# A change to a kernel

A Trainium2 kernel in raw Bass. Each change is traced through the code before it is run; then its result is given, and at the end why.

## The inputs

From the reference program:

~~~python
D_MODEL = 1024
BATCH = 1
SEQ = 512
DEPTH = 2
GRID_W = 64
CTX_LEN = 256
N_MIXERS = 2
NORM_EPS = 1e-6
MLA_HEADS = 8
QK_NOPE = 128
QK_ROPE = 64
V_DIM = 128
Q_LORA = 256
KV_LORA = 128
MLA_WIDTH = MLA_HEADS * V_DIM
MLA_IN_WIDTH = Q_LORA + KV_LORA + QK_ROPE + MLA_WIDTH
ROPE_AXIS_DIM = QK_ROPE // 2
ROPE_THETA = 10000.0
Q_BLOCK = 128
FOURIER_WIDTH = D_MODEL
FOURIER_GROUPS = 8
FOURIER_GROUP_DIM = FOURIER_WIDTH // FOURIER_GROUPS
N_MLA_LAYERS = (DEPTH + 1) // 2
N_FOURIER_LAYERS = DEPTH // 2
ADA_STD = 0.5 * D_MODEL ** -0.5
DEPTH_2 = 1
MOBA_HEADS = 8
MOBA_HEAD_DIM = 64
MOBA_BLOCK = 256
MOBA_TOPK = 3
MOBA_Q_CHUNK = 32
GLA_HEADS = 4
GLA_DK = D_MODEL // 2 // GLA_HEADS
GLA_DV = D_MODEL // GLA_HEADS
GLA_GATE_RANK = 16
GLA_GATE_TAU = 16.0
GLA_CHUNK = 64
T5_BUCKETS = 32
T5_MAX_DIST = 128
D_FF = 4 * D_MODEL
EPS = 1e-6
MOBA_WIDTH = MOBA_HEADS * MOBA_HEAD_DIM
GLA_K_WIDTH = GLA_HEADS * GLA_DK
GLA_V_WIDTH = GLA_HEADS * GLA_DV
D_IN = sum(IN_SPLIT_SIZES)
def setup_inputs(seed=0):
    out = dict(first_inputs(seed))
    for name, value in second_inputs(seed + 1).items():
        if name != "x":
            out[name + "_2"] = value
    return out
def setup_inputs(seed=0):
    import zlib
    import numpy as np
    out = dict(_drawn_inputs(seed))
    spreads = {}
    factors = {'ctx': 7.263,
     'norm_g': 8.0,
     'b_ada': 3.451,
     'mla_g_qa': 8.0,
     'mla_g_kva': 8.0,
     'moba_q_norm_g_2': 8.0,
     'moba_k_norm_g_2': 8.0,
     'gla_gate_bias_2': 4.037,
     'gla_out_norm_g_2': 3.493,
     't5_bias_2': 3.232}
    for name, (base, spread) in spreads.items():
        noise = np.random.default_rng([zlib.crc32(name.encode()), seed]).standard_normal(out[name].shape)
        drawn = base * np.exp(spread * noise) if base else spread * noise
        out[name] = jnp.asarray(drawn.astype(out[name].dtype))
    for name, factor in factors.items():
        out[name] = (out[name] * factor).astype(out[name].dtype)
    return out
~~~

## The kernel

This version passes the check below. Parts that the changes do not touch are left out, as marked.

~~~python
import math
from contextlib import ExitStack
import numpy as np
import concourse.bass as bass
from concourse import mybir
P = 128
T = 512
TC = 256
TK = T + TC
D = 1024
KC = D // P
TT = T // P
# ... lines 13 to 16 left out
ROPE = 64
# ... lines 18 to 35 left out
A0, G1, HD, MO, FG, FZ, FO, MV, MQ, BM, GK, GG, BG, WO, FF = (
    0, 4, 12, 20, 28, 36, 44, 52, 56, 72, 76, 100, 108, 116, 124)
VECS = [("c", 8), ("c_ctx", 8), ("norm_g", 16), ("b_ada", 48), ("final_g", 8), ("norm1", 8), ("norm2", 8),
        ("g_qa", 2), ("g_kva", 1), ("gate_bias", 4), ("out_norm", 2), ("q_norm", 1), ("k_norm", 1)]
ROW = {}
for _n, _r in VECS:
    ROW[_n] = sum(r for _, r in VECS[:len(ROW)])
# ... lines 43 to 95 left out
def build(nc, d):
# ... lines 97 to 101 left out
    with ctx:
# ... lines 103 to 116 left out
        SG = at("gated", 120, [P, KC, T])
# ... lines 118 to 155 left out
        CQ = at("cq", 136, [P, 2, T])
        CK = at("ckv", 140, [P, TK])
        KP = at("kp", 143, [ROPE, TK])
        RQ = at("cq_rstd", 146, [P, T])
        RKV = at("ckv_rstd", 148, [P, TK])
        CQH, CQL = at("cq_hi", 168, [P, 2, T], f32r), at("cq_lo", 172, [P, 2, T], f32r)
        CKH, CKL = at("ckv_hi", 176, [P, TK], f32r), at("ckv_lo", 179, [P, TK], f32r)
        KPH, KPL = at("kp_hi", 182, [ROPE, TK], f32r), at("kp_lo", 185, [ROPE, TK], f32r)
# ... lines 164 to 210 left out
        def bank(b, n=T, o=0):
            return PB[:, b * T + o:b * T + o + n]
# ... lines 213 to 219 left out
        tile_done = sem("tile_done")
# ... lines 221 to 244 left out
        a_raw = sem("a0_copied")
# ... lines 246 to 248 left out
        a_n = sem("a0_normed")
        a_hi, a_lo = sem("a0_hi"), sem("a0_lo")
# ... lines 251 to 256 left out
        def so_far(n, k):
            return {"acc": KC + 2, "ss": 1, "sqrt": 1, "rstd": 1}.get(k, KC) * n
# ... lines 259 to 296 left out
        def tile_no(t0, i, j, per=4):
            return t0 + j if i is None else per * i + (t0 + j)
# ... lines 299 to 303 left out
        def unit_no(j, u):
            return units.index((j, u)) + 1
        def unit_mm_no(j, u):
            return sum(1 for x in units[:unit_no(j, u)] if x[1] < 5)
        @block.sync
        def _(sp):
            def ada_weights(q):
                return d["w_ada"][q // 6, :, (q % 6) * T:(q % 6 + 1) * T].rearrange("(k p) n -> p k n", p=P)
            sp.dma_start(IDENT[:], d["identity"]).then_inc(s_const, 16)
            sp.dma_start(XTOK[:], d["x"].rearrange("(m p) n -> p m n", p=P)).then_inc(s_x, 16)
            for name, rows in VECS:
                src = d[name]
                if name in ("q_norm", "k_norm"):
                    for n in range(2):
                        sp.dma_start(VROWS[ROW[name]:ROW[name] + 1, n * MD:(n + 1) * MD], src).then_inc(s_vec, 16)
                else:
                    sp.dma_start(VROWS[ROW[name]:ROW[name] + rows, :], src).then_inc(s_vec, 16)
            for q in range(2):
                sp.dma_start(AD[q][:], ada_weights(q)).then_inc(s_adaw[q], 16)
            sp.dma_start(CTOK[:], d["ctx"].rearrange("(m p) n -> p m n", p=P)).then_inc(s_ctx, 16)
            sp.dma_start(T5[:], d["t5_bias_2"]).then_inc(s_t5, 16)
            sp.dma_start(HOT[:], d["bucket_hot"]).then_inc(s_t5, 16)
            sp.dma_start(MROW[:], d["mask_row"]).then_inc(s_t5, 16)
            sp.dma_start(COS[:], d["rope_cos"]).then_inc(s_rope, 16)
            sp.dma_start(SIN[:], d["rope_sin"]).then_inc(s_rope, 16)
            sp.dma_start(HSPREAD[:], d["head_spread"]).then_inc(s_mask, 16)
            sp.dma_start(HPICK[:], d["head_pick"]).then_inc(s_mask, 16)
            def load_tile(t0, i, j, src, k, per=4):
                if t0 or j >= 2:
                    sp.wait_ge(lo_done, tile_no(t0 - 1, i, j, per))
                sp.dma_start(RAW[:, j % 2, :].rearrange("p (k n) -> p k n", k=k), src.rearrange("(k p) n -> p k n", p=P))\
                    .then_inc(raw_full[j % 2], 16)
            def load(t0, n, w, c0):
                if n == 1:
                    for j in range(4):
                        load_tile(t0, None, j, w[:, c0 + j * P:c0 + (j + 1) * P], KC)
                else:
                    with sp.Fori(0, n) as i:
                        for j in range(4):
                            load_tile(t0, i, j, w[:, bass.ds(4 * P * i + (c0 + j * P), P)], KC)
            for q in range(2, 4):
                for j in range(2 * q - 4, 2 * q - 2):
                    load_tile(A0, None, j, d["mla_w_in"][:, j * P:(j + 1) * P], KC)
                sp.wait_ge(ada_mm, q - 1)
                sp.dma_start(AD[q % 2][:], ada_weights(q)).then_inc(s_adaw[q % 2], 16)
            sp.wait_ge(bias_row, 1)
            sp.dma_start(toep.ap(), BROW[:].unsqueeze(1).to_broadcast([MH, P, TOEP])).then_inc(bias_out, 16)
            sp.wait_ge(u0_lo, KC)
            def gate_tile(r):
                c0 = QL + KVL + ROPE + r * P
                load_tile(G1 + r - r % 4, None, r % 4, d["mla_w_in"][:, c0:c0 + P], KC)
# ... lines 355 to 365 stand in the diff
                    gate_tile(r + 1)
            gate_tile(7)
            def head_weights(i):
                for j in range(4):
                    sp.wait_ge(lo_done, tile_no(HD - 1, i, j))
                    h = 4 * i + j
                    sp.dma_start(RAW[:, j % 2, 2 * 192:2 * 192 + 256], d["mla_w_kvup"][:, bass.ds(256 * i * 4 + 256 * j, 256)])\
                        .then_inc(kv_raw, 16)
                    sp.wait_ge(kv_raw, 16 * h + 16)
                    sp.dma_start(RAW[:, j % 2, 0:2 * 192].rearrange("p (k n) -> p k n", k=2),
                                 d["mla_w_qup"][:, bass.ds(192 * i * 4 + 192 * j, 192)].rearrange("(k p) n -> p k n", p=P))\
                        .then_inc(raw_full[j % 2], 16)
            with sp.Fori(0, 2) as i:
                head_weights(i)
            load(MO, 2, d["mla_w_out"], 0)
            sp.wait_ge(o_lo, HEADS)
            for r in range(6, 8):
                sp.dma_start(AB[r % 2][:], ada_weights(4 + r)).then_inc(s_adaw[r % 2], 16)
            sp.dma_start(CDR[:], d["dft_dim"]).then_inc(s_dft, 16)
            for m in range(4):
                sp.dma_start(DFR[:, 2 * m:2 * m + 2, :], d["dft_tok"][m].rearrange("(k p) n -> p k n", p=P)).then_inc(s_dft, 16)
            load(FG, 2, d["fno_w_in"], D)
            load(FZ, 2, d["fno_w_in"], 0)
            load(FO, 2, d["fno_w_out"], 0)
            w = d["w_in_2"]
            mw, kw, vw = MH * MD, GH * DK, GH * DV
            sp.wait_ge(f_lo, KC)
            sp.wait_ge(bias_out, 16)
            sp.dma_start(BIAS[:], bass.AP(toep, P - 1, [[TOEP - 1, P], [P * TOEP, MH], [1, T]])).then_inc(s_bias, 16)
            load(MV, 1, w, 2 * mw)
            with sp.Fori(0, 2) as i:
                for j in range(4):
                    load_tile(MQ, i, j, w[:, bass.ds(2 * P * i + (mw * (j // 2) + P * (j % 2)), P)], KC, 8)
                for j in range(4):
                    load_tile(MQ + 4, i, j, w[:, bass.ds(4 * P * i + (3 * mw + 2 * kw + vw + RANK + vw + P * j), P)], KC, 8)
            for j in range(4):
                load_tile(BM, None, j, d["w_branch_moba_2"][:, 2 * P * j:2 * P * (j + 1)], 4)
            sp.wait_ge(o_lo, HEADS + MH)
            sp.dma_start(CMASK[:], d["chunk_causal"]).then_inc(s_mask, 16)
            low = 3 * mw + 2 * kw + vw
            sp.dma_start(LWR[:], w[:, low:low + P].rearrange("(k p) n -> p k n", p=P)).then_inc(s_low, 16)
            sp.dma_start(GUP[:], d["gla_gate_up_2"]).then_inc(s_low, 16)
            with sp.Fori(0, 2) as i:
                for j in range(4):
                    load_tile(GK, i, j, w[:, bass.ds(2 * P * i + (3 * mw + kw * (j // 2) + P * (j % 2)), P)], KC, 12)
                for j in range(4):
                    load_tile(GK + 4, i, j, w[:, bass.ds(2 * DV * i + (3 * mw + 2 * kw + P * j), P)], KC, 12)
                for j in range(4):
                    load_tile(GK + 8, i, j, w[:, bass.ds(2 * DV * i + (low + RANK + P * j), P)], KC, 12)
            load(GG, 2, w, low + RANK + vw + D)
            load(BG, 2, d["w_branch_gla_2"], 0)
# ... lines 417 to 433 left out
        def _(pool):
            def split_lo(t0, i, j, per=4):
                pool.wait_ge(hi_done, tile_no(t0 + 1, i, j, per))
# ... lines 437 to 447 left out
            for j in range(4):
                pool.wait_ge(a_raw, j + 1)
                split_lo(G1, None, j)
            with pool.Fori(0, 2) as i:
                for j in range(4):
                    split_lo(G1 + 4, i, j)
# ... lines 454 to 522 left out
                quarter(i)
            quarter(None)
        @block.scalar
        def _(act):
            def split_hi(t0, i, j, per=4):
                act.wait_ge(raw_full[j % 2], raw_count(t0, i, j, per))
                act.activation(WH[:, j, :], RAW[:, j % 2, :], ACT.Copy).then_inc(hi_done, 1)
            act.wait_ge(cols_done, 1)
            for n in range(2):
                act.activation(CACT[:, :, n], COLS[:, 8 * n:8 * n + 8], ACT.Silu).then_inc(cact_done, 1)
            act.wait_ge(s_x, 16)
            for m in range(TT):
                if m >= 1:
                    act.wait_ge(row_ss, m)
                act.activation(JUNK[:], XTOK[:, m, :], ACT.Square, accum_out=RSC[:, m:m + 1]).then_inc(row_ss, 1)
            act.wait_ge(row_ss, TT)
            act.wait_ge(ones_set, 3)
            act.activation(RSC[:, 0:TT], RSC[:, 0:TT], ACT.Sqrt, scale=1.0 / D, bias=EPST[:]).then_inc(row_ss, 1)
            for c in range(KC):
                act.wait_ge(x_t, c + 1)
                act.activation(HT[:, c, :], bank(c % 4), ACT.Copy).then_inc(x_copied, 1)
            def ada_row_copy(q):
                act.wait_ge(ada_mm, q + 1)
                act.activation(AROW[:, q, :], bank(6)[0:2, :], ACT.Copy).then_inc(ada_row, 1)
            split_hi(A0, None, 0)
            split_hi(A0, None, 1)
            ada_row_copy(0)
            act.wait_ge(s_ctx, 16)
            for m in range(TC // P):
                act.wait_ge(row_ss, TT + 1 + m)
                act.activation(JUNK[:], CTOK[:, m, :], ACT.Square, accum_out=RSC[:, TT + m:TT + m + 1]).then_inc(row_ss, 1)
            act.wait_ge(row_ss, 7)
            act.activation(RSC[:, TT:6], RSC[:, TT:6], ACT.Sqrt, scale=1.0 / D, bias=EPST[:]).then_inc(row_ss, 1)
            split_hi(A0, None, 2)
            split_hi(A0, None, 3)
            for q in range(1, 4):
                ada_row_copy(q)
            act.wait_ge(mod_done, 1)
            for c in range(KC):
                act.activation(UH[:, c, :], XN[:, c, :], ACT.Identity, scale=MULL[0][:, c:c + 1], bias=ADAL[0][:, c:c + 1]).then_inc(u0_hi, 1)
            for c in range(KC):
                act.wait_ge(u0_e, KC + c + 1)
                act.activation(UCH[:, c, :], E[:, c % 2, 0:TC], ACT.Copy).then_inc(u0_hi, 1)
            for j in range(4):
                act.wait_ge(tile_done, j + 1)
                if j < 2:
                    act.activation(CQ[:, j, :], bank(j), ACT.Copy).then_inc(a_raw, 1)
                    act.activation(SQ[:, j, :], bank(j), ACT.Square).then_inc(a_sq, 1)
                elif j == 2:
                    act.wait_ge(a_ss, 2)
                    act.activation(CK[:, 0:TC], bank(4, TC), ACT.Copy)
                    act.activation(SQ[:, 1, 0:TC], bank(4, TC), ACT.Square).then_inc(a_sq, 1)
# ... lines 575 to 581 stand in the diff
            act.activation(RQ[:], bank(6), ACT.Sqrt, scale=1.0 / QL, bias=EPST[:]).then_inc(a_sqrt, 1)
# ... lines 583 to 600 stand in the diff
                    if u == 5:
                        act.wait_ge(tile_done, tile_no(HD + 1, i, j))
                    elif u != 1:
                        act.wait_ge(un_mm, (UPR - 4) * i + unit_mm_no(j, u))
                    if u == 0:
                        act.activation(QNH[:, par, :], bank(0), ACT.Copy).then_inc(un_hi, 1)
                    elif u == 1:
                        act.wait_ge(un_e, 4 * i + (j + 1))
                        act.activation(QPH[:, par, :], QPF[:], ACT.Copy).then_inc(un_hi, 1)
                    elif u == 2:
                        act.activation(KNH[par][:, TC:TK], bank(0), ACT.Copy).then_inc(un_hi, 1)
                    elif u == 3:
                        act.activation(KNH[par][:, 0:TC], bank(0, TC), ACT.Copy).then_inc(un_hi, 1)
                    elif u == 4:
                        act.activation(VAH[:, 0:4, :], bank(0), ACT.Copy).then_inc(un_hi, 1)
                    else:
                        act.activation(VAH[:, 4:6, :], bank(0, TC), ACT.Copy).then_inc(un_hi, 1)
                def exps(j, q):
                    n = 16 * i + (4 * j + q)
                    act.wait_ge(s_max, n + 1)
                    act.activation(PA[:, q % 2, :], PB[:, (4 + 2 * (q % 2)) * T:(4 + 2 * (q % 2)) * T + TK], ACT.Exp, scale=MLA_SCALE,
                                   bias=NMAX[:, q % 2:q % 2 + 1], accum_out=PSUM_[:, q % 2:q % 2 + 1]).then_inc(s_exp, 1)
                def turned(j, q):
                    n = 16 * i + (4 * j + q)
                    act.wait_ge(t_mm, n + 1)
                    act.activation(PTH[:, :, q * P:(q + 1) * P], PB[:, 2 * T:2 * T + TK].rearrange("p (k n) -> p k n", n=P),
                                   ACT.Copy).then_inc(t_hi, 1)
                def rope_raw(j):
                    act.wait_ge(un_mm, (UPR - 4) * i + unit_mm_no(j, 1))
                    act.activation(QPR[:], bank(0)[0:ROPE, :], ACT.Copy).then_inc(un_raw, 1)
                def output(j):
                    act.wait_ge(o_e, 4 * i + (j + 1))
                    act.activation(UH[:, 4 * i + j, :], E[:, 1, :], ACT.Copy).then_inc(o_hi, 1)
                rope_raw(0)
                unit(0, 1)
                unit(0, 0)
                unit(0, 2)
                unit(0, 3)
                exps(0, 0)
                exps(0, 1)
                for j in range(4):
                    nxt = j < 3
                    if nxt:
                        rope_raw(j + 1)
                        unit(j + 1, 1)
                    if j:
                        output(j - 1)
                    if nxt:
                        unit(j + 1, 0)
                    turned(j, 0)
                    if nxt:
# ... lines 652 to 665 left out
                    split_hi(HD + 4, i, j)
                output(3)
            def square_steps(n, t0):
                with act.Fori(0, 2) as i:
                    for j in range(4):
# ... lines 671 to 674 left out
                        split_hi(t0 + 4, i, j)
# ... lines 676 to 686 left out
            with act.Fori(0, 2) as i:
                for j in range(4):
                    act.wait_ge(tile_done, tile_no(FG + 1, i, j))
                    act.activation(SG[:, 4 * i + j, :], bank(j), ACT.Silu)
                    split_hi(FG + 4, i, j)
            with act.Fori(0, 2) as i:
                def z_in(j):
                    act.wait_ge(tile_done, tile_no(FZ + 1, i, j))
# ... lines 695 to 697 left out
                    split_hi(FZ + 4, i, j)
# ... lines 699 to 718 left out
            fg = ROW["final_g"]
            with act.Fori(0, 2) as i:
                for j in range(4):
# ... lines 722 to 730 left out
                    split_hi(FO + 4, i, j)
# ... lines 732 to 737 left out
            for m in range(TT):
                act.wait_ge(tile_done, MV + m + 1)
                act.activation(VH[:, m, :], bank(m), ACT.Copy).then_inc(v_hi, 1)
            for j in range(4):
                split_hi(MQ, None, j)
            with act.Fori(0, 2) as i:
                def gate(j, b):
                    act.wait_ge(tile_done, tile_no(MQ + 5, i, j, 8))
                    act.activation(MX[:, 4 * i + j, :], bank(b), ACT.Copy).then_inc(gm_s, 1)
                    split_hi(MQ + 8, i, j, 8)
                act.wait_ge(o_lo, 4 * i + HEADS)
                for j in range(4):
                    act.wait_ge(tile_done, tile_no(MQ + 1, i, j, 8))
# ... lines 751 to 753 left out
                    split_hi(MQ + 4, i, j, 8)
# ... lines 755 to 796 left out
            for j in range(4):
                act.wait_ge(tile_done, BM + j + 1)
                split_hi(GK, None, j)
# ... lines 800 to 802 left out
            gb = ROW["gate_bias"]
# ... lines 804 to 810 left out
            with act.Fori(0, 2) as i:
                for j in range(4):
                    act.wait_ge(tile_done, tile_no(GK + 1, i, j, 12))
                    act.activation(GQK[:, j, :], bank(j), ACT.Copy).then_inc(g_raw, 1)
                    split_hi(GK + 4, i, j, 12)
# ... lines 816 to 844 left out
                def out_gate(j, b):
                    act.wait_ge(tile_done, tile_no(GK + 9, i, j, 12))
                    act.activation(SG[:, 4 * i + j, :], bank(b), ACT.Copy).then_inc(y_s, 1)
                    split_hi(GK + 12, i, j, 12)
                def root_silu(hh):
# ... lines 850 to 854 left out
                    act.activation(SG[:, bass.ds(4 * i + 2 * hh, 2), :], SG[:, bass.ds(4 * i + 2 * hh, 2), :], ACT.Silu).then_inc(g_si, 1)
# ... lines 856 to 858 left out
                for hh in range(2):
                    for m in range(TT):
                        if m % 2:
                            act.wait_ge(tile_done, tile_no(GK + 4 + 2 * hh, i, m // 2 + 1, 12))
# ... lines 863 to 865 left out
                    for j in range(2 * hh, 2 * hh + 2):
                        split_hi(GK + 8, i, j, 12)
# ... lines 868 to 881 left out
            for c in range(KC):
                act.wait_ge(y_e, c + 1)
                act.activation(YH[:, c, :], SG[:, c, :], ACT.Copy).then_inc(y_hi, 1)
            with act.Fori(0, 2) as i:
                for j in range(4):
                    act.wait_ge(tile_done, tile_no(GG + 1, i, j))
                    act.activation(GSIG[:, 4 * i + j, :], bank(j), ACT.Sigmoid).then_inc(gg_s, 1)
                    split_hi(GG + 4, i, j)
            with act.Fori(0, 2) as i:
                for j in range(4):
                    c = 4 * i + j
                    act.wait_ge(tile_done, tile_no(BG + 1, i, j))
                    split_hi(BG + 4, i, j)
                    act.wait_ge(x_e, c + 1)
                    act.activation(UH[:, c, :], E[:, j % 2, :], ACT.Copy).then_inc(x_hi, 1)
            with act.Fori(0, 2) as i:
                for j in range(4):
# ... lines 899 to 902 left out
                    act.activation(YH[:, c, :], HT[:, c, :], ACT.Copy, scale=COLS[:, bass.ds(4 * i + (ROW["norm2"] + j), 1)])\
                        .then_inc(norm["hi"], 1)
                    split_hi(WO + 4, i, j)
            root(2, 4)
            def quarter(i):
                t0 = FF + 48 * (i is None)
                at8 = lambda k: 24 + k if i is None else 8 * i + k
                for b in range(8):
                    j = b % 4
                    act.wait_ge(tile_done, tile_no(t0 + (b // 4) * 4 + 1, i, j, 16))
# ... lines 913 to 915 left out
                    split_hi(t0 + (b // 4) * 4 + 4, i, j, 16)
# ... lines 917 to 919 left out
                for b in range(8 if i is not None else 4):
                    j = b % 4
                    act.wait_ge(tile_done, tile_no(t0 + 8 + (b // 4) * 4 + 1, i, j, 16))
                    split_hi(t0 + (b // 4) * 4 + 12, i, j, 16)
# ... lines 924 to 930 left out
        def _(v):
# ... lines 932 to 954 left out
                v.tensor_scalar(CTOK[:, m, :], CTOK[:, m, :], RSC[:, TT + m:TT + m + 1], None, ALU.mult).then_inc(x_scaled, 1)
            v.wait_ge(bias_mm, 1)
            v.wait_ge(s_t5, 48)
            v.tensor_tensor(BROW[:], PB[0:MH, 4 * T:4 * T + TOEP], MROW[:], ALU.add).then_inc(bias_row, 1)
            b0 = ROW["b_ada"]
            v.wait_ge(ada_t, 4)
            mod = bank(7, 32).rearrange("p (c n) -> p c n", n=2)
            v.tensor_tensor(ADAL[0][:, 0:16], mod[:, 0:16, 0], COLS[:, b0:b0 + 16], ALU.add)
            link(v.tensor_tensor(ADAC[:], mod[:, 0:16, 1], COLS[:, b0:b0 + 16], ALU.add))
            g0 = ROW["norm_g"]
            v.scalar_tensor_tensor(MULL[0][:], ADAL[0][:, 8:16], 1.0, COLS[:, g0:g0 + 8], ALU.add, ALU.mult)
            v.scalar_tensor_tensor(MULC[:], ADAC[:, 8:16], 1.0, COLS[:, g0:g0 + 8], ALU.add, ALU.mult).then_inc(mod_done, 1)
            v.wait_ge(mod_done, 1)
            v.wait_ge(xn_done, KC)
            for n in range(2 * KC + 1):
                if n < 2 * KC:
                    c, lat = n % KC, n < KC
                    mul, add = (MULL[0], ADAL[0]) if lat else (MULC, ADAC)
                    if not lat:
                        v.wait_ge(xn_t, c + 1)
                    if n >= 2:
                        v.wait_ge(u0_lo, n - 1)
                    v.tensor_scalar(E[:, n % 2, 0:T if lat else TC], XN[:, c, :] if lat else bank(4 + c % 2, TC),
                                    mul[:, c:c + 1], add[:, c:c + 1], ALU.mult, ALU.add).then_inc(u0_e, 1)
                if n >= 1:
                    m = n - 1
                    c, lat = m % KC, m < KC
                    hi, lo = (UH, UL) if lat else (UCH, UCL)
                    v.wait_ge(u0_e, n)
                    v.wait_ge(u0_hi, n)
                    v.tensor_tensor(lo[:, c, :], E[:, m % 2, 0:T if lat else TC], f(hi[:, c, :]), ALU.subtract).then_inc(u0_lo, 1)
            swap = [16 + x for x in range(16)] + list(range(16))
            def rotate(out, src, tmp):
                v.tensor_tensor(out, src, COS[:], ALU.mult)
                link(v.stream_shuffle(tmp, src, swap))
                link(v.tensor_tensor(tmp, tmp, SIN[:], ALU.mult))
                return v.tensor_tensor(out, out, tmp, ALU.add)
            link(v.tensor_scalar(QGAIN[:], COLS[:, ROW["q_norm"]:ROW["q_norm"] + 1], MD ** -0.5, None, ALU.mult))
            def modulation(r):
                v.wait_ge(s_adaw[r % 2], 16 * (2 + r // 2 + 1))
                if r >= 3:
                    v.wait_ge(ada_mm, 4 + r - 2)
                acc, w = AACC[r % 3][:], AD[0] if r == 1 else AB[r % 2]
                link(v.tensor_scalar(acc, w[:, 0, :], CACT[:, 0, 0:1], None, ALU.mult))
                for k in range(1, KC):
                    ins = v.scalar_tensor_tensor(acc, w[:, k, :], CACT[:, k, 0:1], acc, ALU.mult, ALU.add)
                    if k < KC - 1:
                        link(ins)
                ins.then_inc(ada_used, 1)
            for r in range(3):
                modulation(r)
# ... lines 1006 to 1024 stand in the diff
            link(v.tensor_tensor(ADAL[1][:, 0:16], mod[:, 8:24, 0], COLS[:, b0 + 24:b0 + 40], ALU.add))
            link(v.scalar_tensor_tensor(MULL[1][:], ADAL[1][:, 8:16], 1.0, COLS[:, g0 + 8:g0 + 16], ALU.add, ALU.mult))
            with v.Fori(0, 2) as i:
                steps.loop(i, 4 * 10)
                def unit(j, u):
                    par = j % 2
                    v.wait_ge(un_hi, UPR * i + unit_no(j, u))
                    if u == 0:
                        v.tensor_tensor(QNL[:, par, :], bank(0), f(QNH[:, par, :]), ALU.subtract).then_inc(un_lo, 1)
                    elif u == 1:
                        v.tensor_tensor(QPL[:, par, :], QPF[:], f(QPH[:, par, :]), ALU.subtract).then_inc(un_lo, 1)
                    elif u == 2:
                        v.tensor_tensor(KNL[par][:, TC:TK], bank(0), f(KNH[par][:, TC:TK]), ALU.subtract).then_inc(un_lo, 1)
                    elif u == 3:
                        v.tensor_tensor(KNL[par][:, 0:TC], bank(0, TC), f(KNH[par][:, 0:TC]), ALU.subtract).then_inc(un_lo, 1)
                    else:
                        blocks, n = (slice(0, 4), T) if u == 4 else (slice(4, 6), TC)
                        v.tensor_tensor(VAL[:, blocks, :], bank(0, n).rearrange("p (k n) -> p k n", n=P), f(VAH[:, blocks, :]), ALU.subtract)\
                            .then_inc(un_lo, 1)
                def scale(j, q):
                    n, par = 16 * i + (4 * j + q), q % 2
                    v.wait_ge(s_exp, n + 1)
                    link(v.reciprocal(PSUM_[:, 2 + par:3 + par], PSUM_[:, par:par + 1]))
                    v.tensor_scalar(PA[:, par, :], PA[:, par, :], PSUM_[:, 2 + par:3 + par], None, ALU.mult).then_inc(s_scaled, 1)
                def turned(j, q):
                    n = 16 * i + (4 * j + q)
                    v.wait_ge(t_hi, n + 1)
                    v.tensor_tensor(PTL[:, :, q * P:(q + 1) * P], PB[:, 2 * T:2 * T + TK].rearrange("p (k n) -> p k n", n=P),
                                    f(PTH[:, :, q * P:(q + 1) * P]), ALU.subtract).then_inc(t_lo, 1)
                def top(j, q):
                    n, par = 16 * i + (4 * j + q), q % 2
                    v.wait_ge(s_mm, n + 1)
                    link(v.reduce_max(NMAX[:, 2 + par:3 + par], PB[:, (4 + 2 * par) * T:(4 + 2 * par) * T + TK], AX))
                    v.tensor_scalar(NMAX[:, par:par + 1], NMAX[:, 2 + par:3 + par], -MLA_SCALE, None, ALU.mult).then_inc(s_max, 1)
                def rope(j):
                    v.wait_ge(un_raw, 4 * i + (j + 1))
                    rotate(QPF[:], QPR[:], SQ[0:ROPE, 0, :]).then_inc(un_e, 1)
                def output(j):
                    v.wait_ge(o_mm, 4 * i + (j + 1))
                    v.tensor_tensor(E[:, 1, :], bank(1), SG[:, 4 * i + j, :], ALU.mult).then_inc(o_e, 1)
                def output_lo(j):
                    v.wait_ge(o_hi, 4 * i + (j + 1))
                    v.tensor_tensor(UL[:, 4 * i + j, :], E[:, 1, :], f(UH[:, 4 * i + j, :]), ALU.subtract).then_inc(o_lo, 1)
                rope(0)
                for u in first_units:
                    unit(0, u)
                top(0, 0)
                scale(0, 0)
                top(0, 1)
                scale(0, 1)
                for j in range(4):
# ... lines 1076 to 1109 left out
            def residual(n, t0, gate):
                with v.Fori(0, 2) as i:
                    for j in range(4):
                        c = 4 * i + j
                        v.wait_ge(tile_done, tile_no(t0 + 1, i, j))
# ... lines 1115 to 1133 left out
            for r in range(6, 8):
                modulation(r)
# ... lines 1136 to 1141 left out
            with v.Fori(0, 2) as i:
# ... lines 1143 to 1153 left out
                def y_in(j):
# ... lines 1155 to 1158 left out
                    v.tensor_tensor(E[:, j % 2, :].rearrange(two, two=2), bank(6 + j % 2).rearrange("p (two t) -> p two t", two=2),
                                    SG[:, 4 * i + j, :].rearrange(two, two=2), ALU.mult).then_inc(f_e, 1)
# ... lines 1161 to 1175 left out
            fg, g1 = ROW["final_g"], ROW["norm1"]
# ... lines 1177 to 1201 left out
            with v.Fori(0, 2) as i:
# ... lines 1203 to 1205 left out
                def normed(j):
# ... lines 1207 to 1209 left out
                    link(v.tensor_scalar(E[:, j % 2, :], bank(j), QGAIN[:] if j < 2 else COLS[:, ROW["k_norm"]:ROW["k_norm"] + 1], None,
# ... lines 1211 to 1267 left out
            for j in range(4):
                v.wait_ge(tile_done, BM + j + 1)
# ... lines 1270 to 1275 left out
            gb = ROW["gate_bias"]
# ... lines 1277 to 1285 left out
            with v.Fori(0, 2) as i:
# ... lines 1287 to 1324 left out
                def normed(hh):
# ... lines 1326 to 1328 left out
                    og = ROW["out_norm"]
# ... lines 1330 to 1334 left out
                    for x in range(2):
                        c = 4 * i + 2 * hh + x
                        v.tensor_tensor(SG[:, c, :], SG[:, c, :], tmp[x], ALU.mult).then_inc(y_e, 1)
# ... lines 1338 to 1355 left out
            for c in range(KC):
                v.wait_ge(y_hi, c + 1)
                v.tensor_tensor(YL[:, c, :], SG[:, c, :], f(YH[:, c, :]), ALU.subtract).then_inc(y_lo, 1)
            with v.Fori(0, 2) as i:
                steps.loop(i, 4)
                for j in range(4):
                    c = 4 * i + j
                    v.wait_ge(tile_done, tile_no(BG + 1, i, j))
# ... lines 1364 to 1369 left out
            with v.Fori(0, 2) as i:
                for j in range(4):
                    c = 4 * i + j
                    v.wait_ge(tile_done, tile_no(WO + 1, i, j))
                    v.tensor_tensor(HT[:, c, :], bank(j), HT[:, c, :], ALU.add).then_inc(norm["h"], 1)
                    v.wait_ge(norm["hi"], so_far(2, "hi") + c + 1)
                    v.scalar_tensor_tensor(YL[:, c, :], HT[:, c, :], COLS[:, bass.ds(4 * i + (ROW["norm2"] + j), 1)], f(YH[:, c, :]),
# ... lines 1377 to 1379 left out
            def quarter(i):
# ... lines 1381 to 1387 left out
                for b in range(8):
                    v.wait_ge(tile_done, tile_no(t0 + 8 + (b // 4) * 4 + 1, i, b % 4, 16))
# ... lines 1390 to 1399 left out
        def _(pe):
# ... lines 1401 to 1406 left out
            def product(t, j, xh, xl, n=KC, ready=None, before=0):
# ... lines 1408 to 1412 left out
                mm.then_inc(tile_done, 1)
            def linear(t0, xh, xl, ready=None, before=0):
                with pe.Fori(0, 2) as i:
                    for j in range(4):
                        product(tile_no(t0, i, j), j, xh, xl, ready=ready if j == 0 else None, before=before)
# ... lines 1418 to 1439 left out
                    mm.then_inc(ada_t, 1)
            pe.wait_ge(cact_done, 2)
            ada(0)
            pe.wait_ge(diag_done, TT)
            pe.wait_ge(x_copied, KC)
            for m in range(TT):
                mm = pe.matmul(bank(3, P, m * P), ONES[:], DIAG[:, m, :], start=True, stop=True)
            mm.then_inc(rs_mm, 1)
            ada(1)
            pe.wait_ge(s_t5, 48)
            pe.matmul(PB[0:MH, 4 * T:5 * T], T5[:], HOT[:, 0:T], start=True, stop=True)
            pe.matmul(PB[0:MH, 5 * T:5 * T + P], T5[:], HOT[:, T:TOEP], start=True, stop=True).then_inc(bias_mm, 1)
            for q in range(2, 5):
                ada(q)
            def turn_ctx(c):
                if c == 0:
                    pe.wait_ge(x_scaled, 2)
                    pe.wait_ge(bias_row, 1)
                if c >= 2:
                    pe.wait_ge(u0_e, KC + c - 1)
                for m in range(TC // P):
                    mm = pe.transpose(bank(4 + c % 2, P, m * P), CTOK[:, m, c * P:(c + 1) * P], IDENT[:])
                mm.then_inc(xn_t, 1)
            pe.wait_ge(xn_done, KC)
            for j in range(4):
                pe.wait_ge(lo_done, j + 1)
                if j == 2:
                    pe.wait_ge(u0_e, 2 * KC)
                for k in range(KC):
                    if j == 0:
                        pe.wait_ge(u0_lo, k + 1)
                    mm = three(bank(j), wsl(WH, j, k), wsl(WL, j, k), UH[:, k, :], UL[:, k, :], k == 0, k == KC - 1)
                    if j < 2 and k % 2 == 1:
                        turn_ctx(4 * j + k // 2)
                if j >= 2:
                    for k in range(KC):
                        pe.wait_ge(u0_lo, KC + k + 1)
                        mm = three(bank(2 + j, TC), wsl(WH, j, k), wsl(WL, j, k), UCH[:, k, :], UCL[:, k, :], k == 0, k == KC - 1)
                mm.then_inc(tile_done, 1)
                if j == 2:
                    for n in range(2):
                        pe.wait_ge(a_sq, n + 1)
                        pe.matmul(bank(6), ONES[:], SQ[:, n, :], start=n == 0, stop=n == 1).then_inc(a_ss, 1)
            pe.wait_ge(a_sq, 3)
            pe.matmul(bank(4, TC, TC), ONES[:], SQ[:, 1, 0:TC], start=True, stop=True).then_inc(a_ss, 1)
            pe.wait_ge(a_sq, 4)
            pe.matmul(bank(7), ONES[:], SQ[:, 0, :], start=True, stop=True).then_inc(a_ss, 1)
            def modulation(r):
                pe.wait_ge(ada_used, r + 1)
                for b in range(4):
                    mm = pe.matmul(bank(5, 2, 2 * (4 * r + b)), AACC[r % 3][:, b * P:(b + 1) * P], ONES[:, 0:2], start=True, stop=True)
# ... lines 1491 to 1499 stand in the diff
                    if u == first_units[0]:
                        pe.wait_ge(lo_done, tile_no(HD + 1, i, j))
                    if u == 0:
                        pe.wait_ge(un_raw, 4 * i + (j + 1))
                    elif unit_no(j, u) > 1:
                        pe.wait_ge(un_lo, UPR * i + (unit_no(j, u) - 1))
                    wq = lambda w, k, o: w[:, j, 192 * k + o:192 * k + o + P]
                    wk = lambda w, o: w[:, j, 2 * 192 + o:2 * 192 + o + P]
                    if u < 2:
                        for k in range(2):
                            mm = three(bank(0), wq(WH, k, NOPE * u), wq(WL, k, NOPE * u), CQH[:, k, :], CQL[:, k, :], k == 0, k == 1)
                    elif u == 2:
                        mm = three(bank(0), wk(WH, 0), wk(WL, 0), CKH[:, TC:TK], CKL[:, TC:TK], True, True)
                    elif u == 3:
                        mm = three(bank(0, TC), wk(WH, 0), wk(WL, 0), CKH[:, 0:TC], CKL[:, 0:TC], True, True)
                    else:
                        first = 4 * (u - 4)
                        for m in range(first, min(first + 4, TK // P)):
                            s = slice(m * P, (m + 1) * P)
                            mm = three(bank(0, P, (m - first) * P), CKH[:, s], CKL[:, s], wk(WH, P), wk(WL, P), True, True)
                    mm.then_inc(tile_done if u == 5 else un_mm, 1)
                def scores(j, q):
                    n, par = 16 * i + (4 * j + q), q % 2
                    if q == 0:
                        pe.wait_ge(un_lo, UPR * i + unit_no(j, 3))
                    if j or q >= 2:
                        pe.wait_ge(s_exp, n - 1)
                    s = slice(q * P, (q + 1) * P)
                    for b, (k0, k1) in enumerate(((0, T), (T, TK))):
                        out = bank(4 + 2 * par + b, k1 - k0)
                        three(out, QNH[:, j % 2, s], QNL[:, j % 2, s], KNH[j % 2][:, k0:k1], KNL[j % 2][:, k0:k1], True, False)
                        mm = three(out, QPH[:, j % 2, s], QPL[:, j % 2, s], KPH[:, k0:k1], KPL[:, k0:k1], False, True)
                    mm.then_inc(s_mm, 1)
                def turn(j, q):
                    n = 16 * i + (4 * j + q)
                    pe.wait_ge(s_scaled, n + 1)
                    if q >= 1:
                        pe.wait_ge(t_lo, n)
                    for k in range(TK // P):
                        mm = pe.transpose(bank(2, P, k * P), PA[:, q % 2, k * P:(k + 1) * P], IDENT[:])
                    mm.then_inc(t_mm, 1)
                def output(j):
                    pe.wait_ge(un_lo, UPR * i + unit_no(j, 5))
                    pe.wait_ge(t_lo, 16 * i + (4 * j + 4))
                    for k in range(TK // P):
                        mm = three(bank(1), VAH[:, k, :], VAL[:, k, :], PTH[:, k, :], PTL[:, k, :], k == 0, k == TK // P - 1)
                    mm.then_inc(o_mm, 1)
                for u in first_units:
                    unit(0, u)
                scores(0, 0)
                scores(0, 1)
# ... lines 1551 to 1581 left out
            for r in range(6, 8):
                modulation(r)
            pe.wait_ge(s_mask, 32)
            pe.wait_ge(df_lo, 2)
            with pe.Fori(0, 2) as i:
# ... lines 1587 to 1606 left out
                def lin(j):
                    product(tile_no(FZ, i, j), j, UH, UL)
# ... lines 1609 to 1624 left out
            def rows_product(t0, m, b, ready=None, before=0):
# ... lines 1626 to 1632 left out
                mm.then_inc(tile_done, 1)
# ... lines 1634 to 1636 left out
            with pe.Fori(0, 2) as i:
# ... lines 1638 to 1645 left out
                def gate(j, b):
                    pe.wait_ge(lo_done, tile_no(MQ + 5, i, j, 8))
                    for k in range(KC):
                        mm = three(bank(b), wsl(WH, j, k), wsl(WL, j, k), UH[:, k, :], UL[:, k, :], k == 0, k == KC - 1)
                    mm.then_inc(tile_done, 1)
                pe.wait_ge(o_lo, 4 * i + HEADS)
                for j in range(4):
                    product(tile_no(MQ, i, j, 8), j, UH, UL)
# ... lines 1654 to 1705 left out
            def branch(j):
# ... lines 1707 to 1711 left out
                mm.then_inc(tile_done, 1)
# ... lines 1713 to 1727 left out
            with pe.Fori(0, 2) as i:
# ... lines 1729 to 1777 left out
                def out_gate(j, b):
                    pe.wait_ge(lo_done, tile_no(GK + 9, i, j, 12))
# ... lines 1780 to 1783 left out
                    mm.then_inc(tile_done, 1)
                for j in range(4):
                    if j == 2:
                        pe.wait_ge(on_done, 4 * i + 1)
                    product(tile_no(GK, i, j, 12), j, UH, UL)
                for hh in range(2):
                    pe.wait_ge(lo_done, tile_no(GK + 6 + 2 * hh, i, 0, 12))
                    for m in range(TT):
# ... lines 1792 to 1798 left out
                        mm.then_inc(tile_done if m % 2 else gv_mm, 1)
# ... lines 1800 to 1813 left out
            with pe.Fori(0, 2) as i:
                for j in range(4):
                    if j == 2:
                        pe.wait_ge(on_done, 2 * GH + 1)
                    product(tile_no(GG, i, j), j, UH, UL)
# ... lines 1819 to 1823 left out
            def quarter(i):
                t0 = FF + 48 * (i is None)
                for b in range(2, 8):
                    product(tile_no(t0 + (b // 4) * 4, i, b % 4, 16), b % 4, YH, YL)
                for b in range(8):
                    product(tile_no(t0 + 8 + (b // 4) * 4, i, b % 4, 16), b % 4, UH, UL, ready=f_ylo if b == 0 else None,
                            before=24 if i is None else 8 * i)
                if i is not None:
                    for b in range(2):
                        product(tile_no(t0 + 16, i, b, 16), b, YH, YL)
# ... lines 1834 to 1845 left out
_VEC_INPUTS = {"c": "c", "c_ctx": "c_ctx", "norm_g": "norm_g", "b_ada": "b_ada", "final_g": "final_g", "norm1": "norm1_g_2",
               "norm2": "norm2_g_2", "g_qa": "mla_g_qa", "g_kva": "mla_g_kva", "gate_bias": "gla_gate_bias_2",
               "out_norm": "gla_out_norm_g_2", "q_norm": "moba_q_norm_g_2", "k_norm": "moba_k_norm_g_2"}
def kernel(**inputs):
# ... lines 1850 to 1856 left out
    for name in _INPUTS:
# ... lines 1858 to 1862 left out
        elif a.ndim == 3 and a.shape[0] == 1:
# ... lines 1864 to 1873 left out
~~~

## The check

Each version is built for the chip and then run in the instruction-level simulator with its race detector on. The run must end, and the outputs must be finite and agree with the reference within bounds. A version can fail by a data race, a semaphore race, a deadlock, NaN or inf, wrong values, a read of memory that it has not written, or a refusal by the build. The simulator fills memory that was never written with NaN and refuses most reads of bytes that still belong to an earlier tile.

## Change 1, to the kernel above

~~~diff
--- before.py
+++ after.py
@@ -355,11 +355,12 @@
             gate_tile(0)
             gate_tile(1)
             for r in range(6):
+                if r == 2:
+                    gate_tile(2)
+                    gate_tile(3)
                 if r >= 2:
                     sp.wait_ge(ada_used, r - 1)
                 if r == 3:
-                    gate_tile(2)
-                    gate_tile(3)
                     sp.wait_ge(tile_done, 4)
                 sp.dma_start((AD[0] if r == 1 else AB[r % 2])[:], ada_weights(4 + r)).then_inc(s_adaw[r % 2], 16)
                 if r >= 3:
@@ -575,7 +576,6 @@
                     act.activation(SQ[:, 0, :], bank(2), ACT.Square).then_inc(a_sq, 1)
                     act.activation(CK[:, TC:TK], bank(2), ACT.Copy).then_inc(a_raw, 1)
                 else:
-                    act.wait_ge(a_n, 1)
                     act.activation(KP[:, 0:TC], bank(5, TC)[0:ROPE, :], ACT.Copy).then_inc(a_raw, 1)
                 split_hi(G1, None, j)
             act.wait_ge(a_ss, 2)
@@ -583,18 +583,21 @@
             act.wait_ge(a_ss, 4)
             act.activation(RKV[:, 0:TC], bank(4, TC, TC), ACT.Sqrt, scale=1.0 / KVL, bias=EPST[:])
             act.activation(RKV[:, TC:TK], bank(7), ACT.Sqrt, scale=1.0 / KVL, bias=EPST[:]).then_inc(a_sqrt, 1)
-            act.wait_ge(a_raw, 4)
-            act.activation(KPH[:], KP[:], ACT.Copy).then_inc(a_hi, 1)
-            act.wait_ge(a_n, 2)
-            act.activation(CQH[:], CQ[:], ACT.Copy).then_inc(a_hi, 1)
-            act.wait_ge(a_n, 3)
-            act.activation(CKH[:], CK[:], ACT.Copy).then_inc(a_hi, 1)
             act.wait_ge(ada_used, 2)
-            with act.Fori(0, 2) as i:
-                for j in range(4):
-                    act.wait_ge(tile_done, tile_no(G1 + 1, i, j))
-                    act.activation(SG[:, 4 * i + j, :], bank(j), ACT.Silu)
-                    split_hi(G1 + 4, i, j)
+            for r in range(8):
+                act.wait_ge(tile_done, G1 + r + 1)
+                act.activation(SG[:, r, :], bank(r % 4), ACT.Silu)
+                split_hi(G1 + 4 + r - r % 4, None, r % 4)
+                if r == 1:
+                    act.wait_ge(a_raw, 4)
+                    act.wait_ge(a_n, 1)
+                    act.activation(KPH[:], KP[:], ACT.Copy).then_inc(a_hi, 1)
+                elif r == 3:
+                    act.wait_ge(a_n, 2)
+                    act.activation(CQH[:], CQ[:], ACT.Copy).then_inc(a_hi, 1)
+                elif r == 4:
+                    act.wait_ge(a_n, 3)
+                    act.activation(CKH[:], CK[:], ACT.Copy).then_inc(a_hi, 1)
             with act.Fori(0, 2) as i:
                 def unit(j, u):
                     par = j % 2
@@ -1006,19 +1009,20 @@
             v.wait_ge(s_rope, 32)
             v.wait_ge(tile_done, 4)
             rotate(KP[:, TC:TK], bank(3)[0:ROPE, :], E[0:ROPE, 0, :]).then_inc(a_n, 1)
+            gq, gk = ROW["g_qa"], ROW["g_kva"]
+            modulation(3)
             v.wait_ge(a_sqrt, 1)
             link(v.reciprocal(RQ[:], RQ[:]))
-            gq, gk = ROW["g_qa"], ROW["g_kva"]
             v.scalar_tensor_tensor(CQ[:, 0, :], CQ[:, 0, :], COLS[:, gq:gq + 1], RQ[:], ALU.mult, ALU.mult)
             v.scalar_tensor_tensor(CQ[:, 1, :], CQ[:, 1, :], COLS[:, gq + 1:gq + 2], RQ[:], ALU.mult, ALU.mult).then_inc(a_n, 1)
+            modulation(4)
             v.wait_ge(a_sqrt, 2)
             link(v.reciprocal(RKV[:], RKV[:]))
             v.scalar_tensor_tensor(CK[:], CK[:], COLS[:, gk:gk + 1], RKV[:], ALU.mult, ALU.mult).then_inc(a_n, 1)
+            modulation(5)
             for n, (lo, hi, src) in enumerate(((KPL, KPH, KP), (CQL, CQH, CQ), (CKL, CKH, CK))):
                 v.wait_ge(a_hi, n + 1)
                 v.tensor_tensor(lo[:], src[:], f(hi[:]), ALU.subtract).then_inc(a_lo, 1)
-            for r in range(3, 6):
-                modulation(r)
             v.wait_ge(ada_mm, 10)
             mod = bank(5, 64).rearrange("p (c n) -> p c n", n=2)
             v.tensor_tensor(ADAL[0][:, 16:24], mod[:, 0:8, 0], COLS[:, b0 + 16:b0 + 24], ALU.add)
@@ -1491,9 +1495,11 @@
                 mm.then_inc(ada_mm, 1)
             pe.wait_ge(a_raw, 4)
             for r in range(8):
+                if r == 3:
+                    pe.wait_ge(a_n, 1)
                 product(G1 + r, r % 4, UH, UL)
-                if r < 6:
-                    modulation(r)
+                for x in {1: (0, 1), 2: (2,), 4: (3,), 6: (4,), 7: (5,)}.get(r, ()):
+                    modulation(x)
             pe.wait_ge(a_lo, 3)
             with pe.Fori(0, 2) as i:
                 def unit(j, u):
~~~

### Trace

1. The hunks in order.
 - SP: `gate_tile(2)` and `gate_tile(3)` move from r=3 to r=2, ahead of the `ada_used` wait (RAW, raw_full, lo_done).
 - ACT: `act.wait_ge(a_n, 1)` goes from the j=3 branch that writes `KP[:, 0:TC]` from bank 5.
 - ACT: KPH, CQH and CKH copies move into an unrolled 8-trip gate loop at r=1, 3, 4; SG, banks 0-3, a_hi.
 - DVE: modulation(3), (4), (5) are spread between the a_n groups; AACC, AB, ada_used, ada_mm.
 - PE: an `a_n` 1 wait at r=3; modulations regrouped as {1:(0,1), 2:(2), 4:(3), 6:(4), 7:(5)}; bank 5, ada_mm.

2. SP first. `gate_tile(2)` has t0=4, j=2 and waits lo_done >= 5; `gate_tile(3)` waits lo_done >= 6. Can these hold up something they depend on? Tile 4's low half needs `a_raw` >= 1 and its high half; tile 5's needs `a_raw` >= 2. Those follow tile_done 1 and 2 of the A0 products. The A0 products wait on lo_done, u0_lo and u0_e, none of which needs `ada_used`. The tile-0 and tile-1 gate loads were issued earlier. SP then reaches the r=2 weights, so DVE's modulation(2) gets `s_adaw[0]` = 32+16+16 = 64 = 16*(2+1+1). RAW slots are reused only after the low half is done, so raw_full never has two fills of one slot in flight.

3. Remaining SP trips: r=3 waits ada_used 2 and tile_done 4, loads AB[1], then gate_tile(4) waits lo_done 7. r=4 waits ada_used 3, then gate_tile(5) waits 8. r=5 waits ada_used 4, then gate_tile(6) waits 9, and gate_tile(7) waits 10. AB[1] at r=5 replaces r=3's weights, covered by ada_used 4; AB[0] at r=4 replaces r=2's, covered by 3.

4. The removed a_n wait. DVE writes `KP[:, TC:TK]` and reads bank 3; ACT writes `KP[:, 0:TC]` and reads bank 5. Columns and banks are disjoint, and both sides wait tile_done 4. What else did the wait give? `a_raw` 4 used to imply that the rotate was finished, which let PE overwrite bank 3 and let ACT read all of KP. Bank 3: PE products r=0, 1, 2 write banks 0, 1, 2, whose ACT reads come before a_raw 4 on ACT's strict FIFO. r=3 writes bank 3 only after the new `pe.wait_ge(a_n, 1)`, and that a_n increment sits on the rotate's last instruction, after the reads of bank 3, which the inner links order. KPH: at r=1 ACT waits `a_raw` 4 and `a_n` 1 before reading KP, so both halves are complete.

5. The removed wait also preceded ACT's RQ and RKV writes. Could those bytes still belong to something DVE reads in modulation(0..2)? CQ at 136 and CK at 140 were already written without it. RQ spans 146-148 and RKV 148-151. Among modulation operands, only AD[0] ends its use before the rotate; AB, AACC and CACT serve r=3..5 too, when RQ (through r=3) and RKV (through r=4) are live. AD[0] is 16 KiB, the size of SG, and `ada_used` 2 is the retained wait before SG. A buffer reaching both SG and 143 would cover CQ. The address lines are left out, but no overlap follows from the printed ones.

6. DVE and PE modulations. DVE modulation(3) waits ada_mm 4+3-2=5, PE's modulation(0), issued after product r=1. modulation(4) waits 6, also at r=1. modulation(5) waits 7, PE's modulation(2) at r=2. PE's modulation(2) waits ada_used 3, produced before a_n 1. Weight counts: r=3 needs `s_adaw[1]` 64 (q=1, q=3, r=1, r=3); r=4 needs `s_adaw[0]` 80; r=5 needs 80. Each matches SP's issue. AACC[r%3] is rewritten only after the PE read of r-3.

7. A cycle among ACT, DVE, PE and SP?
 - ACT r=0 needs tile 8 raw: SP after r=3, which needs ada_used 2.
 - r=1 needs tile 9: ada_used 3 and lo_done 8, and tile 7's low half needs a_raw 4, already sent. Then a_n 1, which beyond tile_done 4 and `s_rope` 32 needs only modulation(2).
 - r=2 needs tile 10: ada_used 4, so DVE modulation(3), ada_mm 5 from PE r=1. PE r=1's product waits lo_done 6 and its modulation(0) waits ada_used 1.
 - r=3 needs tile_done 8, with PE waiting a_n 1; then a_n 2, which needs a_sqrt 1, sent by ACT before the loop.
 - r=4 needs tile_done 9: lo_done 9 from ACT r=0. Its `split_hi(12)` needs head weights, with SP at lo_done 11, from ACT r=2. Then a_n 3 needs modulation(4) and a_sqrt 2, both available.
 - r=7 needs tile_done 12: PE's modulation(3) and (4) wait ada_used 4 and 5, before any DVE a_hi wait. `split_hi(15)` needs lo_done 14, from r=5.
 DVE waits a_hi 1-3 after modulation(5), so PE's last modulation gets ada_used 6 independently. No cycle closes.

8. Tile indices. The old loop's `split_hi(G1+4, i, j)` at i=1 is tile 8+4+j; the new t0 = 4+4+4 = 12 with j = r%4 gives the same 12..15. The pool's loop still counts hi_done in that order. `raw_count`'s body is left out; both forms denote the same tile number.

9. PSUM and the head entry. Product r=4 to r=7 overwrites bank r%4 after a low half that follows the high half, issued after the Silu on ACT. The first head unit writes bank 0 after a_lo 3, which follows ACT r=4's Silu of bank 0. Banks 1 and 2 are used by `output` and `turn` only after ACT's head copies, behind r=5..7 in its FIFO. Bank 5 is read by DVE after ada_mm 10 = 4+6, and `scores` waits un_lo, later in DVE order.

10. High/low pairs: a_hi still counts KP, CQ, CK, the order in which DVE consumes it. CKH waits a_n 3, CQH a_n 2. SG is now written without waiting on CKH, but SG[:, r] still follows ada_used 2. PE reads CQL and CKL only after a_lo 3.

11. The riskiest change is the bank 3 overwrite once `a_raw` no longer implies the rotate; `pe.wait_ge(a_n, 1)` at r=3 closes it. Counts agree and no wait cycle remains. Residual doubt lies in buffer addresses on lines left out. The forecast is a pass.

Verdict before the run: it passes the check (chance of passing: 87 in 100).

### Result

The version passed the check.

## Why change 1 passed

A near version read memory that it had not written, or went out of bounds:

~~~text
RuntimeError: Attempt to read data for sbuf tensor kp_104 (id: 61) accessed memory that's potentially conflicting with
  - ada_w1_89 (line 106, 
~~~

From that version to this one:

~~~diff
--- before.py
+++ after.py
@@ -584,6 +584,4 @@
             act.activation(RKV[:, 0:TC], bank(4, TC, TC), ACT.Sqrt, scale=1.0 / KVL, bias=EPST[:])
             act.activation(RKV[:, TC:TK], bank(7), ACT.Sqrt, scale=1.0 / KVL, bias=EPST[:]).then_inc(a_sqrt, 1)
-            act.wait_ge(a_raw, 4)
-            act.activation(KPH[:], KP[:], ACT.Copy).then_inc(a_hi, 1)
             act.wait_ge(ada_used, 2)
             for r in range(8):
@@ -591,5 +589,9 @@
                 act.activation(SG[:, r, :], bank(r % 4), ACT.Silu)
                 split_hi(G1 + 4 + r - r % 4, None, r % 4)
-                if r == 3:
+                if r == 1:
+                    act.wait_ge(a_raw, 4)
+                    act.wait_ge(a_n, 1)
+                    act.activation(KPH[:], KP[:], ACT.Copy).then_inc(a_hi, 1)
+                elif r == 3:
                     act.wait_ge(a_n, 2)
                     act.activation(CQH[:], CQ[:], ACT.Copy).then_inc(a_hi, 1)
~~~

The riskiest place is KP, which two engines fill: ACT writes `KP[:, 0:TC]`, and DVE's rotate writes `KP[:, TC:TK]` and signals `a_n`. `activation(KPH[:], KP[:], ACT.Copy)` reads both halves. With the wait before ACT's half gone, `a_raw` 4 no longer implies the rotate. At r == 1 this version takes `act.wait_ge(a_raw, 4)` and then `act.wait_ge(a_n, 1)`, which cover one half each.

The near version copied KPH before the loop behind `a_raw` 4 alone. Its message says the read of `kp_104` met bytes of `ada_w1_89`. The likely bytes are the rotate's half, still holding the old ada weights, since `a_raw` 4 covers ACT's half; the message does not name columns. The deciding rule comes from the code and the message: a read needs waits or an explicit drain that together cover every writer of its bytes. In the kernel before the change, the `a_n` 1 wait ahead of ACT's KP write protected the same copy.

The rotate also reads bank 3. `pe.wait_ge(a_n, 1)` at r == 3 keeps PE's overwrite behind it; no run of a version without that line is shown.

No wait cycle closes: DVE issues modulation(3) to (5) before its `a_hi` waits, so SP's `ada_used` waits and the gate tiles proceed.

On a chip. No chip run of this version is shown, and a pass in the simulator leaves that open.

The trace in hindsight. The forecast was right. Step 4 decided it: it saw that `a_raw` 4 had implied the rotate, and closed both the bank 3 overwrite and the KPH read with the new `a_n` waits. Step 11 ranked bank 3 as riskiest, while the near run failed at the KPH read that step 4 also covered. Step 5 rested on left-out address lines. The message adds that `kp_104` shares bytes with `ada_w1_89`, and the clean run settles the overlap doubt for the simulator. Step 8 rested on the unseen body of `raw_count`, which the pass also supports.

To carry over. When a wait is removed or moved, list every later read and overwrite that a downstream semaphore covered through it. For a buffer filled by two engines, check that the reader now waits for each writer.
